# A change to a kernel

A Trainium2 kernel in Tile for eight cores. Each change is traced through the code before it is run; then its result is given, and at the end why.

## The inputs

From the reference program:

~~~python
D_MODEL = 1024
BATCH = 1
SEQ = 256
DEPTH = 2
MLSTM_HEADS = 4
MLSTM_QK_DIM = 64
MLSTM_V_DIM = 128
MLSTM_CONV = 4
MLSTM_CHUNK = 64
DSA_HEADS = 8
DSA_HEAD_DIM = 64
DSA_LATENT = 128
IDX_HEADS = 8
IDX_DIM = 32
IDX_TOPK_MAX = 256
QUERY_BLOCK = 128
REL_BUCKETS = 32
REL_MAX_DIST = 128
D_FF = 2816
N_EXPERTS = 8
TOP_K = 2
D_FF_EXPERT = 3584
MOE_BLOCK = 256
N_DENSE = (DEPTH + 1) // 2
N_MOE = DEPTH // 2
DN_ALPHA = (2 * DEPTH) ** 0.25
DN_BETA = (8 * DEPTH) ** -0.25
LN_EPS = 1e-5
A_QK = 2 * MLSTM_HEADS * MLSTM_QK_DIM
A_V = MLSTM_HEADS * MLSTM_V_DIM
A_GATE = 2 * MLSTM_HEADS
B_Q = DSA_HEADS * DSA_HEAD_DIM
I_Q = IDX_HEADS * IDX_DIM
PROJ_SIZES = (A_QK, A_V, A_V, A_GATE, B_Q, DSA_LATENT, I_Q, IDX_DIM, IDX_HEADS, D_MODEL, D_MODEL)
D_IN_PROJ = sum(PROJ_SIZES)
kernel_name = 'hybrid_mlstm_dsa_moe_deepnorm'
_drawn_inputs = setup_float32
def setup_float32(seed: int = 0) -> dict:
    key = jax.random.key(0)
    ks = jax.random.split(key, 24)
    nrm = lambda k, shape, sc: jax.random.normal(k, shape, jnp.float32) * sc
    D = D_MODEL
    gate_bias = jnp.stack([nrm(ks[3], (DEPTH, MLSTM_HEADS), 0.1),
                           3.0 + nrm(ks[4], (DEPTH, MLSTM_HEADS), 0.5)], axis=1)
    return {
        'x': nrm(ks[0], (BATCH, SEQ, D), 1.0),
        'w_in': nrm(ks[1], (DEPTH, D, D_IN_PROJ), D ** -0.5),
        'mlstm_conv_w': nrm(ks[2], (DEPTH, MLSTM_CONV, A_QK), MLSTM_CONV ** -0.5),
        'mlstm_gate_bias': gate_bias,
        'mlstm_norm_g': 1.0 + nrm(ks[5], (DEPTH, A_V), 0.02),
        'dsa_kv_norm_g': 1.0 + nrm(ks[6], (DEPTH, DSA_LATENT), 0.02),
        'dsa_w_uk': nrm(ks[7], (DEPTH, DSA_HEADS, DSA_HEAD_DIM, DSA_LATENT), DSA_HEAD_DIM ** -0.5),
        'dsa_w_uv': nrm(ks[8], (DEPTH, DSA_HEADS, DSA_LATENT, DSA_HEAD_DIM), DSA_LATENT ** -0.5),
        'rel_bias': nrm(ks[9], (REL_BUCKETS, DSA_HEADS), 0.5),
        'w_branch_a': nrm(ks[10], (DEPTH, A_V, D), A_V ** -0.5 * DN_BETA),
        'w_branch_b': nrm(ks[11], (DEPTH, B_Q, D), B_Q ** -0.5 * DN_BETA),
        'w_out': nrm(ks[12], (DEPTH, D, D), D ** -0.5 * DN_BETA),
        'ln_g': 1.0 + nrm(ks[13], (DEPTH, 2, D), 0.02),
        'ln_b': nrm(ks[14], (DEPTH, 2, D), 0.02),
        'dense_w_gate': nrm(ks[15], (N_DENSE, D, D_FF), D ** -0.5),
        'dense_w_up': nrm(ks[16], (N_DENSE, D, D_FF), D ** -0.5),
        'dense_w_down': nrm(ks[17], (N_DENSE, D_FF, D), D_FF ** -0.5 * DN_BETA),
        'router_w': nrm(ks[18], (N_MOE, D, N_EXPERTS), D ** -0.5),
        'expert_w_gate': nrm(ks[19], (N_MOE, N_EXPERTS, D, D_FF_EXPERT), D ** -0.5),
        'expert_w_up': nrm(ks[20], (N_MOE, N_EXPERTS, D, D_FF_EXPERT), D ** -0.5),
        'expert_w_down': nrm(ks[21], (N_MOE, N_EXPERTS, D_FF_EXPERT, D), D_FF_EXPERT ** -0.5 * DN_BETA),
    }
def setup_float32(seed=0):
    import zlib
    import numpy as np
    out = dict(_drawn_inputs(seed))
    spreads = {}
    factors = {'mlstm_norm_g': 8.0, 'dsa_kv_norm_g': 8.0, 'rel_bias': 2.688}
    for name, (base, spread) in spreads.items():
        noise = np.random.default_rng([zlib.crc32(name.encode()), seed]).standard_normal(out[name].shape)
        drawn = base * np.exp(spread * noise) if base else spread * noise
        out[name] = __import__('jax').numpy.asarray(drawn.astype(out[name].dtype))
    for name, factor in factors.items():
        out[name] = (out[name] * factor).astype(out[name].dtype)
    return out
def setup_inputs():
    return {k: jnp.asarray(v).astype(jnp.bfloat16) for k, v in setup_float32(0).items()}
~~~

## The kernel

This version passes the check below. Parts that the changes do not touch are left out, as marked.

~~~python
import math
import numpy as np
import ml_dtypes
from concourse import mybir
import concourse.bass as bass
from concourse.kernels.custom_comms.mesh import tile_mesh_einops_device, tile_mesh_allgather_device, tile_mesh_reducescatter_device, tile_mesh_alltoall_device
F32 = mybir.dt.float32
F32R = mybir.dt.float32r
BF = mybir.dt.bfloat16
U32 = mybir.dt.uint32
ACT = mybir.ActivationFunctionType
ALU = mybir.AluOpType
AX = mybir.AxisListType
C8 = ("core_a", "core_b", "hbm")
G = [list(range(8))]
ALPHA = (2 * 2) ** 0.25
EPS = 1e-5
# ... lines 18 to 20 left out
CAP = 112
# ... lines 22 to 37 left out
def _bucket_onehot():
    d = np.arange(512, dtype=np.int64)
    dist = 255 - d
    dd = np.maximum(dist, 0)
    lr = (np.log(np.maximum(dd, 1).astype(np.float32) / np.float32(16)) / np.float32(math.log(8.0))).astype(np.float32)
    large = np.minimum(16 + (lr * np.float32(16)).astype(np.int32), 31)
    bk = np.where(dd < 16, dd, large)
# ... lines 45 to 51 left out
def kernel(tc, ins, outs):
    nc = tc.nc
    bf = ml_dtypes.bfloat16
    pid = nc.partition_id()
# ... lines 56 to 62 left out
    cb = np.concatenate([ident_np, bmask.reshape(128, 256), flip_np], 1).astype(bf)
# ... lines 64 to 90 left out
    st = contextlib.ExitStack()
    with st:
        cp = st.enter_context(tc.sbuf_pool(name="const", bufs=1))
        lw = st.enter_context(tc.sbuf_pool(name="lw", bufs=1))
        xp = st.enter_context(tc.sbuf_pool(name="xp", bufs=1))
        wk = st.enter_context(tc.sbuf_pool(name="wk", bufs=1))
# ... lines 97 to 100 left out
        def PS(name="ps", dt=F32, tag="ps"):
            return pp.tile([128, 512 if dt == F32 else 1024], dt, name=tag, tag=tag, bufs={"ps": 6, "pt": 2}[tag])
        def W(shape, dt, name, bufs=1):
            return wk.tile(shape, dt, name=name, tag=name, bufs=bufs)
        def gate_on(d_, after):
            if after is not None:
                tc.add_manual_dep(d_.ins, after.ins.name, mybir.DependencyInfo(mybir.DependencyClass.Sync, mybir.DependencyReason.DATA), reason="prefetch pacing")
            return d_
        def order(i_, d_):
            tc.add_manual_dep(i_.ins, d_.ins.name, mybir.DependencyInfo(mybir.DependencyClass.NoSync, mybir.DependencyReason.DATA), reason="order")
        wz = cp.tile([128, 512], BF, name="wz")
        nc.vector.memset(wz[:], 0.0)
        def warm(k, tag="pt"):
            ps = PS(tag=tag)
            for _ in range(k):
                nc.tensor.matmul(ps[:], lhsT=wz[:, 0:128], rhs=wz[:], start=True, stop=True)
        sched = contextlib.ExitStack()
        sched.enter_context(tc.manual_schedule(engines={PE}))
# ... lines 119 to 133 left out
        identb = cbs[:, 0:128]
# ... lines 135 to 140 left out
        identf = cfs[:, 0:128]
        ONES = cfs[:, 128:256]
        UPPER = cfs[:, 256:384]
        AVG = cfs[:, 384:512]
        SUP = cms[:, 0:128]
        IOTA = cms[:, 128:384]
        IOTA8 = cms[0:32, 384:392]
# ... lines 148 to 153 left out
        def load_layer(l, w, part, after=None, first=None, part2=None):
            def dma(**kw):
                return gate_on(nc.sync.dma_start(**kw), after)
            win = ins["w_in"][l].rearrange("(k p) c -> p k c", p=128)
            def ld(nm, shape, src):
                t = lw.tile(shape, BF, name=nm, tag=nm, bufs=1)
                dma(out=t[:], in_=src)
                w[nm] = t
                return t
            if part == 0:
                ld("wi", [128, 8, 296], win[:, :, O_BC + 128:O_BC + 424])
                if first is not None:
                    first()
            elif part == 1:
                tv = lw.tile([128, 8, 258], BF, name="wt", tag="wt")
                w["wt"] = tv
                wif = lw.tile([128, 8, 8], BF, name="wif", tag="wif")
                dma(out=wif[:], in_=win[:, :, O_IF:O_IF + 8])
                dma(out=tv[:, :, 0:128], in_=win[:, :, bass.ds(head * 128 + O_V, 128)])
                dma(out=tv[:, :, 128:256], in_=win[:, :, O_BC:O_BC + 128])
                nc.gpsimd.tensor_copy(tv[:, :, 256:257], wif[:, :, bass.ds(head, 1)])
                nc.gpsimd.tensor_copy(tv[:, :, 257:258], wif[:, :, bass.ds(head + 4, 1)])
            else:
                if part2 != "rest":
                    tq = lw.tile([128, 8, 128], BF, name="wqk", tag="wqk")
                    w["wqk"] = tq
                    dma(out=tq[:, :, 0:64], in_=win[:, :, bass.ds(head * 64, 64)])
                    dma(out=tq[:, :, 64:128], in_=win[:, :, bass.ds(head * 64 + 256, 64)])
                if part2 == "qk":
                    return
                ld("wbq", [128, 8, 64], win[:, :, bass.ds(pid * 64 + O_BQ, 64)])
                ld("wuk", [64, 128], ins["dsa_w_uk"][l, 0])
                ld("wo", [128, 8, 128], win[:, :, bass.ds(head * 128 + O_O, 128)])
                ld("wga", [128, 8, 128], win[:, :, bass.ds(pid * 128 + O_GA, 128)])
                ld("wgb", [128, 8, 128], win[:, :, bass.ds(pid * 128 + O_GB, 128)])
                ld("wuv", [128, 64], ins["dsa_w_uv"][l, 0])
                ld("wba", [128, 4, 128], ins["w_branch_a"][l].rearrange("(h p) c -> p h c", p=128))
                ld("wbb", [64, 8, 128], ins["w_branch_b"][l].rearrange("(h p) c -> p h c", p=64))
        def load_wout(l, t=None, qs=range(4), after=None):
            if t is None:
                t = ring.tile([128, 8, 1024], BF, name="wout", tag="wout")
            src = ins["w_out"][l].rearrange("(k p) d -> p k d", p=128)
# ... lines 196 to 198 left out
        def make_ik4(w):
            ik4 = lw.tile([128, 8, 4, 32], BF, name="ik4", tag="ik4")
            for j in range(4):
                (nc.gpsimd if j % 2 else nc.vector).tensor_copy(ik4[:, :, j, :], w["wi"][:, :, 256:288])
            w["ik4"] = ik4
# ... lines 204 to 212 left out
        load_layer(0, L, 0, first=first_)
        load_layer(0, L, 2, part2="qk")
        load_layer(0, L, 1)
        load_layer(0, L, 2, part2="rest")
        nc.gpsimd.dma_start(out=vec[64:72, :].rearrange("(l j) (s c) -> (l j) s c", l=2, s=2),
                            in_=ins["mlstm_conv_w"].rearrange("l j (s h c) -> (l j) s h c", s=2, h=4)[:, :, bass.ds(head, 1), :].rearrange("a s o c -> a s (o c)"))
# ... lines 219 to 224 left out
        for b in range(2):
            for k4 in range(2):
                ps = PS("ps", BF)
                for k in range(4):
                    kt = k4 * 4 + k
                    nc.tensor.transpose(ps[:, k * 128:(k + 1) * 128], xn[:, b, kt * 128:(kt + 1) * 128], identb)
                dst = xT[:, b * 128:(b + 1) * 128, k4 * 4:(k4 + 1) * 4]
                src = ps[:, 0:512].rearrange("p (k t) -> p t k", k=4)
                if k4 == 0:
                    nc.vector.tensor_copy(dst, src)
                else:
                    nc.scalar.activation(dst, src, ACT.Copy)
        warm(4)
        make_ik4(L)
        gbf = cp.tile([128, 4], F32, name="gbf")
        nc.gpsimd.tensor_copy(gbf[:], gb[:])
        epst = cp.tile([128, 4], F32, name="epst")
        nc.gpsimd.memset(epst[:, 0:2], EPS)
        nc.gpsimd.memset(epst[:, 2:4], -0.5)
        mhalf = cp.tile([128, 32], F32, name="mhalf")
        nc.gpsimd.memset(mhalf[:], -0.5)
        onesb = cp.tile([1, 128], F32, name="ones1")
        nc.gpsimd.memset(onesb[:], 1.0)
# ... lines 248 to 253 stand in the diff
        hank = cp.tile([128, 2, 256], BF, name="hank")
        dgcs = {}
        bvds = []
        def tables():
            psv = PS("ps", BF)
            nc.tensor.transpose(psv[:, 0:76], vec[:], identb[0:76, 0:76])
            nc.scalar.activation(vecT[:, 0:72], psv[:, 0:72], ACT.Copy)
            nc.scalar.activation(vecT[:, 72:74], psv[:, 72:74], ACT.Copy, scale=0.5)
            nc.scalar.activation(vecT[:, 74:76], psv[:, 74:76], ACT.Copy)
# ... lines 263 to 265 left out
            nc.scalar.activation(bvr[:], psb[0:1, :], ACT.Copy)
            bvd = dp.tile([512], BF, name="bvd")
            nc.scalar.dma_start(out=bvd[:], in_=bvr[:])
            bvds.append(bvd)
        def hankel():
            bvd = bvds[0]
            for b in range(2):
                base = bvd[128 - 128 * b:]
                src = bass.AP(tensor=base.tensor, offset=base.offset, ap=[[1, 128], [1, 256]])
                nc.scalar.dma_start(out=hank[:, b, :], in_=src)
        def make_dgc(l, after):
            dgc = lw.tile([128, 4, 128], F32R, name="dgc", tag="dgc")
            for j in range(4):
                c = 64 + l * 4 + j
                gate_on(nc.gpsimd.tensor_scalar(dgc[:, j, :], identf, vecT[:, c:c + 1], None, ALU.mult), after)
# ... lines 281 to 283 left out
        dd = ring.tile([128, 3, 1024], BF, name="dd", tag="s1")
        load_wout(0, wout, range(1))
        rw = cp.tile([128, 8, 8], BF, name="rw")
        def load_gu(a_, nm_, after):
                gate_on(nc.sync.dma_start(out=dgu[:, a_], in_=ins[nm_][0].rearrange("(k p) f -> p k f", p=128)), after)
        def load_down(after):
            for d_ in (
                nc.sync.dma_start(out=dd[:, 0:2, :], in_=ins["dense_w_down"][0, 0:256, :].rearrange("(f p) d -> p f d", p=128)),
                nc.sync.dma_start(out=dd[0:96, 2, :], in_=ins["dense_w_down"][0, 256:352, :]),
            ):
                gate_on(d_, after)
        def rpow(out, in_):
            n = out.shape[1]
            nc.gpsimd.tensor_tensor(out, in_, epst[:, 0:n], ALU.add)
            nc.gpsimd.tensor_tensor(out, out, epst[:, 2:2 + n], ALU.pow)
        def rhs_all(x, kt):
            return x[:, :, kt]
        def lhs_blk(x, kt, b):
            return x[:, b * 128:(b + 1) * 128, kt]
        e_g = ins["expert_w_gate"][0, 0].rearrange("(k p) f -> p k f", p=128)
        e_u = ins["expert_w_up"][0, 0].rearrange("(k p) f -> p k f", p=128)
        e_d = ins["expert_w_down"][0, 0].rearrange("(c f p) d -> p c f d", p=128, f=2)
        SLOTS = ["s2", "s3", "s4", "s5", "s0", "s1", ((lw, "wi", 2368), (lw, "wt", 2064), (wk, "evac1", 2048)), "wout"]
        chunks = []
# ... lines 308 to 313 stand in the diff
                c, q = divmod(n_piece[0], 3)
                if c >= N_CH:
                    return
                n_piece[0] += 1
                if q == 0:
                    chunks.append([])
                tag = SLOTS[c % len(SLOTS)]
                if isinstance(tag, str):
                    if q == 0:
                        big = ring.tile([128, 3, 2048], BF, name="chunk", tag=tag)
                        chunks[c] = [big[:, i, :] for i in range(3)]
                    t = chunks[c][q]
                else:
                    pool, nm, pad = tag[q]
                    t = pool.tile([128, pad], BF, name="piece", tag=nm)[:, 0:2048]
                    chunks[c].append(t)
                if q < 2:
                    d_ = nc.sync.dma_start(out=t.rearrange("p (k f) -> p k f", k=8), in_=(e_g, e_u)[q][:, :, c * 256:(c + 1) * 256])
                else:
                    d_ = nc.sync.dma_start(out=t.rearrange("p (f d) -> p f d", f=2), in_=e_d[:, c])
                gate_on(d_, after)
        def mixer(l, w, X, hp, wout, mid=lambda a: None):
            with tc.manual_schedule(engines={mybir.EngineType.Activation}):
                return mixer_(l, w, X, hp, wout, mid)
        def mixer_(l, w, X, hp, wout, mid):
            xh = X[0]
            nX = len(X)
# ... lines 341 to 350 left out
            with hi_():
                for s in range(nX):
                    f_ = nc.vector.tensor_copy(own[:, s, :, :], X[s][:, bass.ds(pid * 32, 32), :])
# ... lines 354 to 393 left out
                for r in range(8):
                    src = psc[0:32, 0:256] if r == 0 else sc[:]
# ... lines 396 to 409 left out
            uq = W([128, 260], F32R, "uq")
# ... lines 411 to 482 left out
            i_ = nc.gpsimd.tensor_tensor(th[:], th[:], cvx[:], ALU.mult)
# ... lines 484 to 486 left out
            with hi_():
                pst = PS("ps", BF)
# ... lines 489 to 496 left out
            da = W([128, 2, 128], F32, "da")
# ... lines 498 to 511 left out
            with hi_():
                P = W([128, 2, 256], F32, "P")
# ... lines 514 to 517 left out
                for b in range(2):
                    nk = 128 * (b + 1)
                    for kb in range(b + 1):
                        f_ = nc.tensor.matmul(psL[b][:, kb * 128:(kb + 1) * 128], lhsT=selA[:].rearrange("p r q k -> p (r q) k")[:, b * 128:(b + 1) * 128, kb], rhs=identb, start=False, stop=(kb == b))
# ... lines 522 to 568 left out
            nc.gpsimd.tensor_tensor(emt[:], Mn[:, 1:2], Bc[:, bass.ds(half, 1)], ALU.subtract)
            nc.scalar.activation(emt[:], emt[:], ACT.Exp)
            to = W([128, 128], F32, "to")
            nc.scalar.activation(to[:], pso[:, bass.ds(half * 128, 128)], ACT.Tanh, scale=0.5)
            nc.gpsimd.tensor_scalar(to[:], to[:], 1.0, vecT[:, 72 + l:73 + l], ALU.add, ALU.mult)
            with hi_():
                if not hp:
                    warm(2)
# ... lines 577 to 580 left out
                ol = wk.tile([128, 256], RX, name="ol", tag="ol")
                nc.scalar.activation(ol[:], psO[:, 0:256], ACT.Copy)
            sw = wk.tile([128, 2, 128], RX, name="sw", tag="sw")
            with hi_():
                nc.vector.tensor_tensor(sw[:], wT[:], psS[:, 0:256].rearrange("p (k t) -> p k t", k=2), ALU.mult)
            if not hp:
                warm(1)
            psn = PS()
            for kb in range(2):
                nc.tensor.matmul(psn[:, 0:129], lhsT=sw[:, kb, :], rhs=va[:, kb, :], start=(kb == 0), stop=(kb == 1))
            ns = W([128, 4], F32, "ns")
            bs = W([128, 6], F32, "bs")
            mv = W([128, 2], F32, "mv")
            nc.vector.bn_stats(bs[:], psn[:, 0:128])
            nc.vector.tensor_scalar(ns[:, 3:4], psn[:, 128:129], emt[:], None, ALU.max)
            nc.vector.scalar_tensor_tensor(ns[:, 0:1], psn[:, 128:129], -1.0, ns[:, 3:4], ALU.mult, ALU.max)
            nc.vector.bn_aggr(mv[:], bs[:])
# ... lines 598 to 604 stand in the diff
                nc.tensor.matmul(psy[0:64, 0:256], lhsT=wuv[:], rhs=ol[:], start=True, stop=True)
                ybs = wk.tile([64, nS, 256], BF, name="ybs", tag="ybs")
                nc.scalar.activation(ybs[:, 0, :], psy[0:64, 0:256], ACT.Copy)
                if hp:
                    nc.vector.tensor_tensor(ybs[:, 1, :], psy[0:64, 0:256], ybs[:, 0, :], ALU.subtract)
                ybA = wk.tile([64, 8, nS, 256], BF, name="ybA", tag="ybA")
                tile_mesh_allgather_device(tc, ybA[:], ybs[:], "R p s t -> S p R s t", replica_groups=G)
# ... lines 612 to 614 left out
            if not hp:
                gate1 = branch_gate(1, "wgb")
                warm(3)
            psh = PS()
            nc.tensor.transpose(psh[:, 0:128], hn[:], identf)
            if hp:
                gate1 = branch_gate(1, "wgb")
            yas = wk.tile([128, nS, 128], BF, name="yas", tag="yas")
            if hp:
                ya = W([128, 128], F32, "ya")
                nc.vector.tensor_tensor(ya[:], psh[:, 0:128], to[:], ALU.mult)
                nc.scalar.activation(yas[:, 0, :], ya[:], ACT.Copy)
                nc.vector.tensor_tensor(yas[:, 1, :], ya[:], yas[:, 0, :], ALU.subtract)
            else:
                nc.vector.tensor_tensor(yas[:, 0, :], psh[:, 0:128], to[:], ALU.mult)
            yaA = wk.tile([128, 8, nS, 128], BF, name="yaA", tag="yaA")
            tile_mesh_allgather_device(tc, yaA[:], yas[:], "R p s t -> S p R s t", replica_groups=G, stream="ya")
# ... lines 632 to 637 left out
            for h in range(8):
                for s in range(nS):
                    f_ = nc.tensor.matmul(psBb[:, 0:256], lhsT=w["wbb"][:, h, :], rhs=ybA[:, h, s, :], start=(h == 0 and s == 0), stop=(h == 7 and s == nS - 1))
                    if h == 0 and s == 0:
                        mid("merge", f_)
            nc.vector.scalar_tensor_tensor(mb[:], tg[:, 1, :], 1.0, psBb[:, 0:256], ALU.add, ALU.mult)
            psA = PS()
            for h in range(4):
                for s in range(nS):
                    nc.tensor.matmul(psA[:, 0:256], lhsT=w["wba"][:, h, :], rhs=yaA[:, 2 * h:2 * h + 2, s, :], start=(h == 0 and s == 0), stop=(h == 3 and s == nS - 1))
            nc.vector.scalar_tensor_tensor(ma[:], tg[:, 0, :], 1.0, psA[:, 0:256], ALU.add, ALU.mult)
            mg = wk.tile([128, 8, nS, 32], BF, name="mg", tag="mg")
            mav, mbv = (t[:].rearrange("p (r t) -> p r t", r=8) for t in (ma, mb))
            if hp:
                nc.vector.tensor_tensor(ma[:], ma[:], mb[:], ALU.add)
                nc.scalar.activation(mg[:, :, 0, :], mav, ACT.Copy)
                nc.vector.tensor_tensor(mg[:, :, 1, :], mav, mg[:, :, 0, :], ALU.subtract)
            else:
                nc.vector.tensor_tensor(mg[:, :, 0, :], mav, mbv, ALU.add)
            mgO = wk.tile([128, 8, nS, 32], BF, name="mgO", tag="mgO")
            tile_mesh_alltoall_device(tc, mgO[:].rearrange("p r s t -> p r (s t)"), mg[:].rearrange("p r s t -> p r (s t)"), replica_groups=G)
            warm(6)
            psZ = PS()
            m = nS * 32
            for cb in range(8):
                for kt in range(8):
# ... lines 664 to 711 stand in the diff
        def gather_x(xo, dst):
            xs = W([128, 2, 256], BF, "xs")
            xf = xo[:].rearrange("p t k -> p (t k)")
            nc.scalar.activation(xs[:, 0], xf, ACT.Copy)
            nc.vector.tensor_tensor(xs[:, 1], xf, xs[:, 0], ALU.subtract)
            for s in range(2):
                tile_mesh_allgather_device(tc, dst[s][:].rearrange("p (R t) k -> p R (t k)", R=8), xs[:, s], "R p f -> S p R f", replica_groups=G, stream="x%d" % s)
            return dst
        glu_n = [0]
        def glu_tmp():
            k = glu_n[0] % 2
            glu_n[0] += 1
            tags = (("ma", "ql", "z"), ("mb", "ckT", "zj"))[k]
            return [wk.tile([128, 256], F32, name=nm, tag=t) for nm, t in zip(("th2", "s1", "hf"), tags)]
        def glu(psg, psu, hT, np_, N, lo):
            th, s1, h = glu_tmp()
            nc.scalar.activation(th[0:np_, 0:N], psg, ACT.Tanh, scale=0.5)
            nc.vector.scalar_tensor_tensor(s1[0:np_, 0:N], th[0:np_, 0:N], 1.0, psg, ALU.add, ALU.mult)
            nc.vector.scalar_tensor_tensor(h[0:np_, 0:N], s1[0:np_, 0:N], 0.5, psu, ALU.mult, ALU.mult)
            nc.scalar.activation(hT, h[0:np_, 0:N], ACT.Copy)
            nc.vector.tensor_tensor(lo, h[0:np_, 0:N], hT, ALU.subtract)
        L1 = {}
        wout1 = []
        def mid0(where, f_):
            if where == "sel":
                load_wout(0, wout, range(1, 4), f_)
# ... lines 738 to 745 stand in the diff
                load_small(f_)
                load_pieces(6, f_)
            elif where == "sel":
                load_pieces(2, f_)
            elif where == "merge":
                load_pieces(1, f_)
# ... lines 752 to 758 stand in the diff
        for f in range(3):
            n = fs[f]
            psg = PS()
            psu = PS()
            for (pt, wt) in ((psg, 0), (psu, 1)):
                for s in range(2):
                    for kt in range(8):
                        i = s * 8 + kt
# ... lines 767 to 814 stand in the diff
        xN = wk.tile([128, 2, 1024], BF, name="xN", tag="ybA")
        with tc.high_priority():
            lg = W([32, 8], F32, "lg")
            nc.vector.tensor_copy(lg[:], psR[0:32, 0:8])
            mm = W([32, 8], F32, "mm")
            nc.vector.max(mm[:], lg[:])
            ix = W([32, 8], U32, "ix")
            nc.vector.max_index(ix[:], mm[:], lg[:])
# ... lines 823 to 861 stand in the diff
        def gather_tokens(s0, n, nm):
            xg = wk.tile([128, 8, n], BF, name="xg" + nm, tag="xg" + nm)
            per = 512 // n if n <= 128 else 2
            for k0 in range(0, 8, per):
                kn = min(per, 8 - k0)
                psx = PS()
                for k in range(kn):
                    for j in range(2):
                        nc.tensor.matmul(psx[:, k * n:(k + 1) * n], lhsT=xN[:, j, (k0 + k) * 128:(k0 + k + 1) * 128], rhs=Pm[:, j, s0:s0 + n], start=(j == 0), stop=(j == 1))
                nc.vector.tensor_copy(xg[:, k0:k0 + kn, :], psx[:, 0:kn * n].rearrange("p (k n) -> p k n", n=n))
            return xg
        hTa = [wk.tile([128, 2, 128], BF, name="hTa%d" % i, tag="hTa%d" % i) for i in range(2)]
        for t_ in hTa:
            nc.gpsimd.memset(t_[:, :, CAP:128], 0.0)
        def gate_up(ch, xg, n, hT):
            fn = 2 if 4 * n <= 512 else 1
            for f0 in range(0, 2, fn):
                psg = PS()
                for a in range(2):
                    for fi in range(fn):
                        for kt in range(8):
                            o = kt * 256 + (f0 + fi) * 128
                            nc.tensor.matmul(psg[:, (a * fn + fi) * n:(a * fn + fi + 1) * n], lhsT=ch[a][:, o:o + 128], rhs=xg[:, kt, :], start=(kt == 0), stop=(kt == 7))
# ... lines 885 to 887 left out
                nc.scalar.activation(th[:, 0:m], psg[:, 0:m], ACT.Tanh, scale=0.5)
                nc.vector.scalar_tensor_tensor(s1[:, 0:m], th[:, 0:m], 1.0, psg[:, 0:m], ALU.add, ALU.mult)
                nc.vector.scalar_tensor_tensor(hv, s1[:, 0:m].rearrange("p (f n) -> p f n", n=n), 0.5, psg[:, m:2 * m].rearrange("p (f n) -> p f n", n=n), ALU.mult, ALU.mult)
        def down(ch, hT, psY, first, last, ms):
            for fi in range(2):
                for mi, (m0, mn) in enumerate(ms):
                    for cc in range(2):
                        nc.tensor.matmul(psY[mi][cc][0:mn, :], lhsT=hT[:, fi, m0:m0 + mn], rhs=ch[2][:, fi * 1024 + cc * 512:fi * 1024 + (cc + 1) * 512], start=(first and fi == 0), stop=(last and fi == 1))
        xg = gather_tokens(0, CAP, "a")
        gl = W([128, 2, 2], BF, "gl")
        nc.vector.tensor_copy(gl[:, :, 0], gate[:])
        nc.vector.tensor_tensor(gl[:, :, 1], gate[:], gl[:, :, 0], ALU.subtract)
        def slots(s0, n):
            psg = PS()
            for j in range(2):
                nc.tensor.matmul(psg[0:n, 0:2], lhsT=Pm[:, j, s0:s0 + n], rhs=gl[:, j, :], start=(j == 0), stop=(j == 1))
            g_ = W([128, 2], F32, "g_")
            nc.vector.tensor_copy(g_[0:n, :], psg[0:n, 0:2])
            gs = W([128, 1], F32, "gs")
            nc.vector.tensor_tensor(gs[0:n, :], g_[0:n, 0:1], g_[0:n, 1:2], ALU.add)
            psp2 = PS("ps", BF)
            for j in range(2):
                nc.tensor.transpose(psp2[0:n, j * 128:(j + 1) * 128], Pm[:, j, s0:s0 + n], identb)
            PmT = W([128, 256], BF, "PmT")
            nc.scalar.activation(PmT[0:n, :], psp2[0:n, 0:256], ACT.Copy)
            return gs, PmT
        gs, PmT = slots(0, CAP)
        psY = [[PS(tag="pt"), PS(tag="pt")]]
        for c in range(N_CH + 1):
            if c < N_CH:
                load_pieces(3 * (c + 1) - n_piece[0])
# ... lines 919 to 936 stand in the diff
                    elif c == 0:
                        nc.scalar.activation(dst, src, ACT.Copy)
                    else:
                        nc.vector.tensor_copy(dst, src)
        scatter(ysb, PmT, CAP, False)
        sched.close()
        with tc.If(cntv > CAP):
            n2 = 256 - CAP
            xg2 = gather_tokens(CAP, n2, "b")
            ms = [(0, 128), (128, n2 - 128)]
            psY2 = [[PS(), PS()], [PS(), PS()]]
            for c in range(N_CH):
                t = ring.tile([128, 3, 2048], BF, name="chunk", tag=("s2", "s3", "s4", "s5", "s0", "s1")[c % 6])
                t = [t[:, i, :] for i in range(3)]
                for q in range(2):
                    nc.sync.dma_start(out=t[q].rearrange("p (k f) -> p k f", k=8), in_=(e_g, e_u)[q][:, :, c * 256:(c + 1) * 256])
                nc.sync.dma_start(out=t[2].rearrange("p (f d) -> p f d", f=2), in_=e_d[:, c])
                hT = W([128, 2, n2], BF, "hTb")
                gate_up(t, xg2, n2, hT)
                down(t, hT, psY2, c == 0, c == N_CH - 1, ms)
# ... lines 957 to 972 stand in the diff
~~~

## The check

Each version is built for the chip and then run in the instruction-level simulator with its race detector on. The run must end, and the outputs must be finite and agree with the reference within bounds. A version can fail by a data race, a semaphore race, a deadlock, NaN or inf, wrong values, a read of memory that it has not written, or a refusal by the build. The simulator fills memory that was never written with NaN and refuses most reads of bytes that still belong to an earlier tile. Tile gives a tile its slot at its first write; tiles of one tag take their slots in the order in which the code first writes them, while other ready work may be reordered; a deadlock over slots is found when the kernel is built.

## Change 1, to the kernel above

~~~diff
--- before.py
+++ after.py
@@ -248,6 +248,11 @@
         avgn = cp.tile([128, 2], F32, name="avgn")
         nc.gpsimd.memset(avgn[:, 0:1], -1.0 / 1024.0)
         nc.gpsimd.memset(avgn[:, 1:2], 1.0 / 1024.0)
+        epsc = cp.tile([1, 1], F32, name="epsc")
+        nc.gpsimd.memset(epsc[:], EPS / (ALPHA * ALPHA))
+        onesB = cp.tile([128, 128], BF, name="onesB")
+        nc.gpsimd.memset(onesB[:], 1.0)
+        supB = cp.tile([128, 128], BF, name="supB")
         vecT = cp.tile([128, 76], F32, name="vecT")
         LNG = vecT[:, 0:32].rearrange("p (l a k) -> p l a k", l=2, a=2)
         LNB = vecT[:, 32:64].rearrange("p (l a k) -> p l a k", l=2, a=2)
@@ -308,6 +313,7 @@
         def load_small(after):
             gate_on(nc.sync.dma_start(out=rw[:], in_=ins["router_w"][0].rearrange("(k p) e -> p k e", p=128)), after)
             gate_on(nc.sync.dma_start(out=cms[:], in_=t_cm[:, :]), after)
+            nc.gpsimd.tensor_copy(supB[:], SUP)
         n_piece = [0]
         def load_pieces(k, after=None):
             for _ in range(k):
@@ -598,7 +604,7 @@
             nc.vector.scalar_tensor_tensor(ns[:, 1:2], ns[:, 0:1], EPS, ns[:, 0:1], ALU.mult, ALU.mult)
             nc.vector.tensor_tensor(ns[:, 1:2], ns[:, 1:2], mv[:, 1:2], ALU.add)
             nc.gpsimd.tensor_tensor(ns[:, 2:3], ns[:, 1:2], mhalf[:, 0:1], ALU.pow)
-            hn = W([128, 128], F32, "hn")
+            hn = wk.tile([128, 128], F32, name="hn", tag="da")
             nc.vector.tensor_scalar(hn[:], psn[:, 0:128], mv[:, 0:1], ns[:, 2:3], ALU.subtract, ALU.mult)
             with hi_():
                 psy = PS()
@@ -664,48 +670,65 @@
                     f_ = nc.tensor.matmul(psZ[:, cb * m:(cb + 1) * m], lhsT=(wout[0] if l else wout)[:, kt, cb * 128:(cb + 1) * 128], rhs=mgO[:, kt, :, :], start=(kt == 0), stop=(kt == 7))
             mid("wout", f_)
             return psZ[:, 0:8 * m].rearrange("p (c s t) -> p s t c", c=8, t=32), own
+        def whole(t):
+            return t[:]
+        def toks(h):
+            return lambda t: t[:, 16 * h:16 * h + 16, :]
+        def cols(h):
+            return lambda t: t[:, :, 4 * h:4 * h + 4]
         def layer_norm(parts, xr, coef, l, a, nm, final=False, post=None, stat=None):
             z = W([128, 32, 8], F32, "z")
-            st_ = W([128, 2, 32], F32, "st")
+            st_ = W([128, 32], F32, "st")
+            zj = W([128, 32, 8], F32, "zj")
             cur = xr
-            for p_ in parts:
-                f_ = nc.vector.scalar_tensor_tensor(z[:], p_, coef / ALPHA, cur, ALU.mult, ALU.add)
-                cur = z[:]
+            for p_, piece in parts:
+                f_ = nc.vector.scalar_tensor_tensor(piece(z), p_, coef / ALPHA, piece(cur), ALU.mult, ALU.add)
+                if piece is whole:
+                    cur = z
+                else:
+                    nc.scalar.activation(piece(zj), piece(z), ACT.Square)
             if stat is not None:
                 stat(f_)
-            zj = W([128, 32, 8], F32, "zj")
-            nc.scalar.activation(zj[:], z[:], ACT.Square)
-            nc.vector.tensor_reduce(st_[:, 0, :], z[:], axis=AX.X, op=ALU.add)
+            if parts[0][1] is whole:
+                nc.scalar.activation(zj[:], z[:], ACT.Square)
+            nc.vector.tensor_reduce(st_[:], z[:], axis=AX.X, op=ALU.add)
             psa = PS()
-            warm(6)
-            nc.tensor.matmul(psa[0:32, 64:66], lhsT=st_[:, 0, :], rhs=avgn[:], start=True, stop=True)
+            psm = PS()
+            warm(3)
+            nc.tensor.matmul(psa[0:32, 2:3], lhsT=onesb[0:1, 0:32], rhs=epsc[:], start=True, stop=False)
             for c in range(8):
-                nc.tensor.matmul(psa[0:32, 66:67], lhsT=zj[:, :, c], rhs=avgn[:, 1:2], start=(c == 0), stop=(c == 7))
-            nc.tensor.matmul(psa[:, 0:32], lhsT=AVG, rhs=st_[:, 0, :], start=True, stop=True)
-            warm(6)
-            sa = W([32, 2], F32, "sa")
+                nc.tensor.matmul(psa[0:32, 0:2], lhsT=z[:, :, c], rhs=avgn[:], start=False, stop=False)
+            for c in range(8):
+                nc.tensor.matmul(psa[0:32, 2:3], lhsT=zj[:, :, c], rhs=avgn[:, 1:2], start=False, stop=(c == 7))
+            nc.tensor.matmul(psm[:, 0:32], lhsT=AVG, rhs=st_[:], start=True, stop=True)
+            warm(5)
+            sa = W([32, 4], F32, "sa")
             with tc.high_priority():
-                nc.vector.tensor_copy(sa[:, 0:1], psa[0:32, 64:65])
-                nc.vector.tensor_tensor(sa[:, 1:2], sa[:, 0:1], psa[0:32, 65:66], ALU.mult)
-                nc.vector.scalar_tensor_tensor(sa[:, 1:2], psa[0:32, 66:67], EPS / (ALPHA * ALPHA), sa[:, 1:2], ALU.add, ALU.add)
-                nc.gpsimd.tensor_tensor(sa[:, 1:2], sa[:, 1:2], mhalf[0:32, 0:1], ALU.pow)
+                nc.vector.tensor_copy(sa[:, 0:3], psa[0:32, 0:3])
+                nc.vector.scalar_tensor_tensor(sa[:, 3:4], sa[:, 1:2], sa[:, 0:1], sa[:, 2:3], ALU.mult, ALU.add)
+                nc.gpsimd.tensor_tensor(sa[:, 3:4], sa[:, 3:4], mhalf[0:32, 0:1], ALU.pow)
                 dg = W([32, 32], F32, "dg")
-                nc.vector.tensor_scalar(dg[:], identf[0:32, 0:32], sa[:, 1:2], None, ALU.mult)
+                nc.vector.tensor_scalar(dg[:], identf[0:32, 0:32], sa[:, 3:4], None, ALU.mult)
             psd = PS()
             nc.tensor.matmul(psd[:, 0:32], lhsT=ONES[0:32, :], rhs=dg[:], start=True, stop=True)
             if post is not None:
                 post()
-            def bt(t):
-                return t.unsqueeze(2).broadcast_to([128, 32, 8])
+            def bt(t, n=8):
+                return t.unsqueeze(2).broadcast_to([128, 32, n])
             def bk(t):
-                return t.unsqueeze(1).broadcast_to([128, 32, 8])
-            nc.vector.tensor_tensor(z[:], z[:], bt(psa[:, 0:32]), ALU.subtract)
+                return t.unsqueeze(1).broadcast_to([128, 32, t.shape[1]])
+            nc.vector.tensor_tensor(z[:], z[:], bt(psm[:, 0:32]), ALU.subtract)
             nc.vector.tensor_tensor(z[:], z[:], bk(LNG[:, l, a, :]), ALU.mult)
+            if final:
+                o = []
+                for h in range(2):
+                    hs = slice(4 * h, 4 * h + 4)
+                    t = W([128, 32, 4], BF, "of%d" % h)
+                    nc.vector.tensor_tensor(z[:, :, hs], z[:, :, hs], bt(psd[:, 0:32], 4), ALU.mult)
+                    nc.vector.tensor_tensor(t[:], z[:, :, hs], bk(LNB[:, l, a, hs]), ALU.add)
+                    o.append(t)
+                return o
             nc.vector.tensor_tensor(z[:], z[:], bt(psd[:, 0:32]), ALU.mult)
-            if final:
-                o = W([128, 32, 8], BF, "ofin")
-                nc.vector.tensor_tensor(o[:], z[:], bk(LNB[:, l, a, :]), ALU.add)
-                return o
             xo = xp.tile([128, 32, 8], F32, name=nm, tag={"x1": "xa", "x2": "xb", "x3": "xa"}[nm])
             nc.vector.tensor_tensor(xo[:], z[:], bk(LNB[:, l, a, :]), ALU.add)
             return xo
@@ -738,8 +761,6 @@
             elif where == "wout":
                 load_gu(0, "dense_w_gate", f_)
                 load_gu(1, "dense_w_up", f_)
-                load_layer(1, L1, 0, f_)
-                make_ik4(L1)
         def mid1(where, f_):
             if where == "own":
                 load_wout(1, wout1[0], range(2, 4), f_)
@@ -752,7 +773,7 @@
             elif where == "wout":
                 load_pieces(4, f_)
         pm, own0 = mixer(0, L, [xT], True, wout, mid0)
-        x1 = layer_norm([pm[:, 0], pm[:, 1]], own0[:, 0], 0.5, 0, 0, "x1", post=lambda: warm(14))
+        x1 = layer_norm([(pm[:, 0], whole), (pm[:, 1], whole)], own0[:, 0], 0.5, 0, 0, "x1", post=lambda: warm(12))
         X1 = gather_x(x1, XTs)
         hTs = wk.tile([128, 2, 3, 256], BF, name="hTs", tag="yaA")
         fs = [128, 128, 96]
@@ -767,48 +788,44 @@
                         f_ = nc.tensor.matmul(pt[0:n, 0:256], lhsT=dgu[:, wt, kt, f * 128:f * 128 + n], rhs=rhs_all(X1[s], kt), start=(i == 0), stop=(i == 15))
                         if not wout1:
                             load_down(f_)
+                            load_layer(1, L1, 0, f_)
+                            make_ik4(L1)
                             load_layer(1, L1, 1, f_)
                             load_layer(1, L1, 2, f_)
                             wout1.append(load_wout(1, qs=range(2), after=f_))
             glu(psg[0:n, 0:256], psu[0:n, 0:256], hTs[0:n, 0, f, :], n, 256, hTs[0:n, 1, f, :])
-        red = W([128, 2, 16, 8], F32, "redf")
-        for hf in range(2):
-            ev = wk.tile([128, 8, 16, 8], F32, name="ev", tag="evac%d" % hf)
-            for c4 in range(2):
-                psW = PS()
-                for c in range(4):
-                    i = 0
-                    for f in range(3):
-                        for s in range(2):
-                            rt = hTs[0:fs[f], s, f, :].rearrange("p (S h t) -> p S h t", h=2, t=16)[:, :, hf, :]
-                            nc.tensor.matmul(psW[:, c * 128:(c + 1) * 128], lhsT=dd[0:fs[f], f, (c4 * 4 + c) * 128:(c4 * 4 + c + 1) * 128], rhs=rt, start=(i == 0), stop=(i == 5))
-                            i += 1
-                dst = ev[:, :, :, c4 * 4:(c4 + 1) * 4].rearrange("p S t c -> p (S t) c")
-                src = psW[:].rearrange("p (c m) -> p m c", c=4)
-                if c4 == 0:
-                    nc.scalar.activation(dst, src, ACT.Copy)
-                else:
-                    nc.vector.tensor_copy(dst, src)
-            tile_mesh_einops_device(
-                tc, red[:, hf].rearrange("p t c -> p (t c)"), ev[:].rearrange("p S t c -> p S (t c)"),
-                reduce="R p S n -> S p n", op=ALU.add, replica_groups=G, stream="rs%d" % hf)
-        warm(28)
-        x2 = layer_norm([red[:].rearrange("p h t c -> p (h t) c")], x1[:], 1.0, 0, 1, "x2", post=lambda: warm(14), stat=lambda f_: load_pieces(3, f_))
+        red = [W([128, 16, 8], F32, "redf%d" % h) for h in range(2)]
+        with tc.manual_schedule(engines={mybir.EngineType.Pool}):
+            for hf in range(2):
+                ev = wk.tile([128, 8, 16, 8], F32, name="ev", tag="evac%d" % hf)
+                psW = [PS(), PS()]
+                def dense_down(c4, ff):
+                    for c in range(4):
+                        for f in ff:
+                            for s in range(2):
+                                rt = hTs[0:fs[f], s, f, :].rearrange("p (S h t) -> p S h t", h=2, t=16)[:, :, hf, :]
+                                nc.tensor.matmul(psW[c4][:, c * 128:(c + 1) * 128], lhsT=dd[0:fs[f], f, (c4 * 4 + c) * 128:(c4 * 4 + c + 1) * 128], rhs=rt, start=(c == 0 and f == 0 and s == 0), stop=(c == 3 and f == 2 and s == 1))
+                if hf == 0:
+                    for c4 in range(2):
+                        dense_down(c4, (0, 1))
+                for c4 in range(2):
+                    dense_down(c4, (2,) if hf == 0 else (0, 1, 2))
+                    dst = ev[:, :, :, c4 * 4:(c4 + 1) * 4].rearrange("p S t c -> p (S t) c")
+                    src = psW[c4][:].rearrange("p (c m) -> p m c", c=4)
+                    if c4 == 0:
+                        nc.scalar.activation(dst, src, ACT.Copy)
+                    else:
+                        nc.vector.tensor_copy(dst, src)
+                tile_mesh_einops_device(
+                    tc, red[hf][:].rearrange("p t c -> p (t c)"), ev[:].rearrange("p S t c -> p S (t c)"),
+                    reduce="R p S n -> S p n", op=ALU.add, replica_groups=G, stream="rs%d" % hf)
+        warm(18)
+        x2 = layer_norm([(red[h][:], toks(h)) for h in range(2)], x1, 1.0, 0, 1, "x2", post=lambda: warm(12), stat=lambda f_: load_pieces(3, f_))
         X2 = gather_x(x2, XTs)
         pm, _ = mixer(1, L1, X2, False, wout1, mid1)
-        x3 = layer_norm([pm[:, 0]], x2[:], 0.5, 1, 0, "x3", post=lambda: warm(4))
+        x3 = layer_norm([(pm[:, 0], whole)], x2, 0.5, 1, 0, "x3", post=lambda: warm(4))
         x3b = W([128, 32, 8], BF, "x3b")
         nc.scalar.activation(x3b[:], x3[:], ACT.Copy)
-        def to_natural(xb, nm, after=(None, None)):
-            ps = PS("ps", BF)
-            for kt in range(8):
-                nc.tensor.transpose(ps[0:32, kt * 128:(kt + 1) * 128], xb[:, :, kt], identb)
-            t = W([32, 1024], BF, "nat")
-            for i_, d_ in ((nc.scalar.activation(t[:, 0:512], ps[0:32, 0:512], ACT.Copy), after[0]),
-                           (nc.vector.tensor_copy(t[:, 512:1024], ps[0:32, 512:1024]), after[1])):
-                if d_ is not None:
-                    order(i_, d_)
-            return t
         psR = PS()
         for kt in range(8):
             nc.tensor.matmul(psR[0:32, 0:8], lhsT=x3b[:, :, kt], rhs=rw[:, kt, :], start=(kt == 0), stop=(kt == 7))
@@ -823,39 +840,50 @@
             ixf = W([32, 2], F32, "ixf")
             nc.vector.tensor_copy(ixf[:], ix[:, 0:2])
             dl = W([32, 2], F32, "dl")
-            nc.vector.tensor_tensor(dl[:, 0:1], mm[:, 1:2], mm[:, 0:1], ALU.subtract)
-            fx_ = nc.scalar.activation(dl[:, 1:2], dl[:, 0:1], ACT.Exp)
-            nc.vector.tensor_scalar(dl[:, 0:1], dl[:, 1:2], 1.0, None, ALU.add)
-            nc.vector.reciprocal(dl[:, 0:1], dl[:, 0:1])
-            nc.vector.tensor_tensor(dl[:, 1:2], dl[:, 0:1], dl[:, 1:2], ALU.mult)
+            nc.vector.tensor_tensor(dl[:, 0:1], mm[:, 0:1], mm[:, 1:2], ALU.subtract)
+            nc.scalar.activation(dl[:, 1:2], dl[:, 0:1], ACT.Tanh, scale=0.5)
+            o1 = W([32, 8], F32, "o1")
+            o2 = W([32, 8], F32, "o2")
+            nc.vector.tensor_scalar(o1[:], IOTA8, ixf[:, 0:1], 0.5, ALU.is_equal, ALU.mult)
+            nc.vector.tensor_scalar(o2[:], IOTA8, ixf[:, 1:2], 0.5, ALU.is_equal, ALU.mult)
+            g2 = W([32, 8], F32, "g2")
+            nc.vector.tensor_tensor(g2[:], o1[:], o2[:], ALU.subtract)
+            nc.vector.tensor_tensor(o1[:], o1[:], o2[:], ALU.add)
             ga = W([32, 8], F32, "ga")
-            g2 = W([32, 8], F32, "g2")
-            nc.vector.tensor_scalar(g2[:], IOTA8, ixf[:, 1:2], dl[:, 1:2], ALU.is_equal, ALU.mult)
-            nc.vector.tensor_scalar(ga[:], IOTA8, ixf[:, 0:1], dl[:, 0:1], ALU.is_equal, ALU.mult)
-            fg_ = nc.vector.tensor_tensor(ga[:], ga[:], g2[:], ALU.add)
+            nc.vector.scalar_tensor_tensor(ga[:], g2[:], dl[:, 1:2], o1[:], ALU.mult, ALU.add)
         gA = W([128, 2, 8], F32, "gA")
         tile_mesh_allgather_device(
             tc, gA[:].rearrange("p j e -> p (j e)"), ga[:], "R (i j) e -> S (R i) (j e)",
             sizes={"i": 16, "j": 2}, replica_groups=G, stream="x1")
-        x3n = to_natural(x3b, "x3n", (fx_, fg_))
+        pst = PS("ps", BF)
+        for kt in range(8):
+            nc.tensor.transpose(pst[0:32, kt * 128:(kt + 1) * 128], x3b[:, :, kt], identb)
+        x3n = W([32, 1024], BF, "nat")
+        for h in range(2):
+            nc.scalar.activation(x3n[:, h * 512:(h + 1) * 512], pst[0:32, h * 512:(h + 1) * 512], ACT.Copy)
         tile_mesh_allgather_device(
             tc, xN[:].rearrange("p j d -> p (j d)"), x3n[:], "R (i j) d -> S (R i) (j d)",
             sizes={"i": 16, "j": 2}, replica_groups=G, stream="x0")
         warm(9)
+        msk = W([128, 2], F32, "msk")
+        mskb = W([128, 2], BF, "mskb")
         gate = W([128, 2], F32, "gate")
-        f_ = nc.vector.tensor_copy(gate[:], gA[:, :, bass.ds(pid, 1)])
+        with tc.high_priority():
+            f_ = nc.vector.tensor_scalar(mskb[:], gA[:, :, bass.ds(pid, 1)].rearrange("p j o -> p (j o)"), 0.0, None, ALU.is_gt)
+            nc.vector.tensor_copy(msk[:], mskb[:])
         load_pieces(24 - n_piece[0], f_)
-        msk = W([128, 2], F32, "msk")
-        nc.vector.tensor_scalar(msk[:], gate[:], 0.0, None, ALU.is_gt)
+        nc.gpsimd.tensor_copy(gate[:], gA[:, :, bass.ds(pid, 1)].rearrange("p j o -> p (j o)"))
         psp = PS()
-        nc.tensor.matmul(psp[:, 0:2], lhsT=SUP, rhs=msk[:], start=True, stop=False)
-        nc.tensor.matmul(psp[:, 1:2], lhsT=ONES, rhs=msk[:, 0:1], start=False, stop=True)
-        nc.tensor.matmul(psp[:, 2:4], lhsT=ONES, rhs=msk[:], start=True, stop=True)
+        nc.tensor.matmul(psp[:, 0:2], lhsT=supB[:], rhs=mskb[:], start=True, stop=False)
+        nc.tensor.matmul(psp[:, 1:2], lhsT=onesB[:], rhs=mskb[:, 0:1], start=False, stop=True)
+        nc.tensor.matmul(psp[:, 2:4], lhsT=onesB[:], rhs=mskb[:], start=True, stop=True)
+        warm(4)
         pos = W([128, 4], F32, "pos")
-        nc.vector.tensor_copy(pos[:], psp[:, 0:4])
         Pm = W([128, 2, 256], BF, "Pm")
-        for j in range(2):
-            nc.vector.tensor_scalar(Pm[:, j, :], IOTA, pos[:, j:j + 1], msk[:, j:j + 1], ALU.is_equal, ALU.mult)
+        with tc.high_priority():
+            nc.vector.tensor_copy(pos[:], psp[:, 0:4])
+            for j in range(2):
+                nc.vector.tensor_scalar(Pm[:, j, :], IOTA, pos[:, j:j + 1], msk[:, j:j + 1], ALU.is_equal, ALU.mult)
         cnt = W([1, 1], mybir.dt.int32, "cnt")
         nc.vector.tensor_tensor(cnt[:], pos[0:1, 2:3], pos[0:1, 3:4], ALU.add)
         cntv = nc.values_load(cnt[0:1, 0:1], min_val=0, max_val=256)
@@ -919,18 +947,20 @@
                 gate_up(chunks[c], xg, CAP, hTa[c % 2])
             if c:
                 down(chunks[c - 1], hTa[(c - 1) % 2], psY, c == 1, c == N_CH, [(0, 128)])
-        ysb = wk.tile([128, 1024], BF, name="ysb", tag="yaA")
-        nc.scalar.activation(ysb[0:CAP, 0:512], psY[0][0][0:CAP, :], ACT.Copy, scale=gs[0:CAP, :])
-        nc.vector.tensor_scalar(ysb[0:CAP, 512:1024], psY[0][1][0:CAP, :], gs[0:CAP, :], None, ALU.mult)
-        ev = wk.tile([128, 8, 16, 2, 8], BF, name="ev", tag="evac0")
+        ysb = [wk.tile([128, 512], BF, name="ysb%d" % c, tag=("yaA", "P")[c]) for c in range(2)]
+        for h in range(2):
+            hs = slice(256 * h, 256 * h + 256)
+            nc.scalar.activation(ysb[0][0:CAP, hs], psY[0][0][0:CAP, hs], ACT.Copy, scale=gs[0:CAP, :])
+            nc.vector.tensor_scalar(ysb[1][0:CAP, hs], psY[0][1][0:CAP, hs], gs[0:CAP, :], None, ALU.mult)
+        evs = [wk.tile([128, 8, 16, 2, 4], BF, name="ev%d" % h, tag="evac%d" % h) for h in range(2)]
         def scatter(ysb, PmT, n, add):
             for c2 in range(4):
                 psZ = PS()
                 for c in range(2):
                     cb = c2 * 2 + c
-                    nc.tensor.matmul(psZ[:, c * 256:(c + 1) * 256], lhsT=ysb[0:n, cb * 128:(cb + 1) * 128], rhs=PmT[0:n, :], start=True, stop=True)
+                    nc.tensor.matmul(psZ[:, c * 256:(c + 1) * 256], lhsT=ysb[cb // 4][0:n, (cb % 4) * 128:(cb % 4 + 1) * 128], rhs=PmT[0:n, :], start=True, stop=True)
                 for c in range(2):
-                    dst = ev[:, :, :, :, c2 * 2 + c].rearrange("p R i j -> p R j i")
+                    dst = evs[c2 // 2][:, :, :, :, c2 % 2 * 2 + c].rearrange("p R i j -> p R j i")
                     src = psZ[:, c * 256:(c + 1) * 256].rearrange("p (j R i) -> p R j i", j=2, R=8)
                     if add:
                         nc.vector.tensor_tensor(dst, src, dst, ALU.add)
@@ -957,16 +987,26 @@
             for mi, (m0, mn) in enumerate(ms):
                 gs2, PmT2 = slots(CAP + m0, mn)
                 for c in range(2):
-                    nc.vector.tensor_scalar(ysb[0:mn, c * 512:(c + 1) * 512], psY2[mi][c][0:mn, :], gs2[0:mn, :], None, ALU.mult)
+                    nc.vector.tensor_scalar(ysb[c][0:mn, :], psY2[mi][c][0:mn, :], gs2[0:mn, :], None, ALU.mult)
                 scatter(ysb, PmT2, mn, True)
-        redb = W([128, 32, 8], BF, "redb")
-        tile_mesh_reducescatter_device(
-            tc, redb[:].rearrange("p t c -> p (t c)"), ev[:].rearrange("p S i j c -> p S (i j c)"),
-            "R p S n -> S p n", replica_groups=G)
-        of = layer_norm([redb[:]], x3[:], 1.0, 1, 1, "xo", final=True)
-        on = to_natural(of, "on")
-        oA = wk.tile([128, 2, 1024], BF, name="oA", tag="yaA")
-        tile_mesh_allgather_device(
-            tc, oA[:].rearrange("p j d -> p (j d)"), on[:], "R (i j) d -> S (R i) (j d)",
-            sizes={"i": 16, "j": 2}, replica_groups=G)
-        nc.sync.dma_start(out=outs[0][0].rearrange("(p j) d -> p j d", j=2), in_=oA[:])
+        redb = [W([128, 32, 4], BF, "redb%d" % h) for h in range(2)]
+        with tc.manual_schedule(engines={mybir.EngineType.Pool}):
+            for h in range(2):
+                tile_mesh_einops_device(
+                    tc, redb[h][:].rearrange("p t c -> p (t c)"), evs[h][:].rearrange("p S i j c -> p S (i j c)"),
+                    reduce="R p S n -> S p n", op=ALU.add, replica_groups=G, stream="rs%d" % h)
+        of = layer_norm([(redb[h][:], cols(h)) for h in range(2)], x3, 1.0, 1, 1, "xo", final=True)
+        for h in range(2):
+            pst = PS("ps", BF)
+            for kt in range(4):
+                nc.tensor.transpose(pst[0:32, kt * 128:(kt + 1) * 128], of[h][:, :, kt], identb)
+            on = wk.tile([32, 512], BF, name="on%d" % h, tag=("nat", "uq")[h])
+            if h == 0:
+                nc.scalar.activation(on[:], pst[0:32, 0:512], ACT.Copy)
+            else:
+                nc.vector.tensor_copy(on[:], pst[0:32, 0:512])
+            oA = wk.tile([128, 2, 512], BF, name="oA%d" % h, tag=("yaA", "ybA")[h])
+            tile_mesh_allgather_device(
+                tc, oA[:].rearrange("p j d -> p (j d)"), on[:], "R (i j) d -> S (R i) (j d)",
+                sizes={"i": 16, "j": 2}, replica_groups=G, stream="x%d" % h)
+            nc.sync.dma_start(out=outs[0][0].rearrange("(p j) d -> p j d", j=2)[:, :, h * 512:(h + 1) * 512], in_=oA[:])
~~~

### Trace

1. Hunks in order.
 - Constants: `epsc`, `onesB`, `supB` join pool const.
 - `load_small`: a Pool copy `SUP` to `supB`.
 - `hn` moves to tag "da".
 - `layer_norm`: parts become (AP, piece) pairs; `psm` is a new bank; sums go through `psa` columns 0 to 2; the final form splits in two.
 - `mid0`: `load_layer(1, L1, 0)` and `make_ik4` move to the first dense matmul.
 - Dense down: `psW` pairs, partial groups, `red` split, Pool order fixed.
 - Router: tanh gates, bf16 mask, `supB`/`onesB` operands.
 - Tail: `ysb`, `evs`, `redb`, `of`, `on`, `oA` in halves over tags yaA, P, evac0/1, nat, uq, ybA and streams rs0/1, x0/1.

2. Sources of the new constants. `epsc` and `onesB` are memset in full. `supB` is written only in `load_small`, called from a mid hook whose neighbour is `load_pieces(6, f_)`, so before the router. The copy follows the `cms` DMA in program order, hence carries its dependency. `onesb` (1x128 F32) and `onesB` are different names; the K=1 matmul uses the former and its memset is printed.

3. Does `psa` accumulate correctly with one start? `psa[0:32, 2:3]` with `start=True` clears the bits of the whole bank on quadrant 0 and sets column 2. The Trainium skill's PSUM page says a matmul without the first flag overwrites where the bit is clear. At c=0 `psa[0:32, 0:2]` finds columns 0 and 1 clear and overwrites; c=1 to 7 add. Column 2 starts at eps/alpha², then eight `zj` terms add, stop at c=7. `psm` is another tile, so its start cannot clear these bits.
 Values: sa0 = -mean, sa1 = mean, sa2 = E[z²]+eps; `sa[:,1]*sa[:,0]+sa[:,2]` is var+eps, to the power -0.5. That matches the old formula.

4. Pieces. For x1 both are `whole`: the second trip has cur = z and reads z[:], then Square over the whole. For x2, trip h=0 writes tokens 0:16 of z and zj from `red[0]` [128,16,8]; trip h=1 tokens 16:32; cur stays x1. For the last norm, `cols(0)` and `cols(1)` take 0:4 and 4:8 of the last axis with `redb` [128,32,4]. All 256 elements of z and zj are written before the reduce. `own0[:, 0]` takes `t[:]` as an AP. In the final part `bk(LNB[:, l, a, hs])` has shape[1]=4 and broadcasts to [128,32,4], equal to `of` and to `bt(...,4)`. Closed by shape.

5. PSUM slots: "ps" has 6. A norm holds psa, psm, psd: 3. The dense part holds up to psg/psu of f=2 plus two `psW`, then two more for hf=1; the glu pairs end without needing any `psW`. No cycle: PE order is psg/psu first, then `psW`. The warm calls in the last norm take "pt" after the `ysb` copies free `psY`.

6. Dense groups. hf=0: `dense_down(0,(0,1))`, then c4=1, then f=2 for each. Start only at c=0, f=0, s=0, the first matmul in that bank; c=1 to 3 write disjoint 128-column ranges with clear bits and overwrite at f=0, s=0, then add through f=1 and f=2. Stop falls at c=3, f=2, s=1, the last one. hf=1 runs (0,1,2) with c outer: start is again first and stop last. All outputs have M=128, so every quadrant is covered. Contraction rows are 128, 128, 96, same on both operands. The closure reads the current `hf` and `psW`, since it is called inside its own trip.

7. Moved load. `load_layer(1, L1, 0, f_)` writes tag "wi", whose layer-0 readers ended in mixer 0; layer-1 `wi` and `ik4` are read in mixer 1, later. The next "wi" tenant is chunk 6, after `load_pieces(24 - n_piece[0], f_)`. In code order the tag goes layer 0, layer 1, piece.

8. Tag evac1 now has dense `ev`, chunk 6's third piece, then `evs[1]`. Could that block? Counts of pieces: 3+6+2+1+4=16, so the 24 call loads pieces 16 to 23, chunk 6 being 18 to 20. Its last read is `down(chunks[6])` at c=7; `evs[1]` is first written after c=14. SLOTS index 6 would return at chunk 14, but N_CH=3584/256=14 ends at 13. No cycle.

9. Other shared slots. `ysb[1]` 1024 B in P (2048 B), after both mixers. `on1` 1024 B in uq (1040 B). `oA0` 2048 B in yaA follows `ysb[0]`, also written in the If; `oA1` in ybA follows `xN`, read by `gather_tokens` in the If. `hn` 512 B in da (1024 B); the readers of `da` are left out, but `da` is written well before `wT` feeds `sw` and `psn`, on which `hn` depends.

10. Space: added epsc 32, onesB 256, supB 256, o1 32, o2 32, mskb 32 = 640 B. Removed hn 512 and half of st 128 = 640 B. The splits of redf, redb and ofin keep their sums. Net zero.

11. Router. Top weight is 0.5+0.5·tanh(d/2), second 0.5-0.5·tanh(d/2), with d = mm0-mm1: the two-way softmax. `g2` reads o1 before the in-place add. Unselected experts give exactly 0. The mask is 0/1, exact in bf16; `psp` sums are fp32. `supB`, `onesB`, `mskb` are all bf16. The rearrange "p j o -> p (j o)" merges j with a unit dim; that the builder merges such a dim is not shown. Pool reads SBUF only.

12. Tail maps. cb = 2·c2+c; `ysb[cb // 4]` column block cb%4, `evs[c2 // 2]` index c2%2·2+c = cb%4. The collective flattens (i j c) to (t c) as before, per half. Output halves go to columns h·512. In the If, `ysb[c][0:mn]` and add into `evs` use the same split.

13. Pool order around the einops calls: rs0 then rs1 on each core alike, and nothing in rs0 needs rs1. The internals and stream reuse with bf16 are not shown; the pattern string equals the replaced reduce-scatter's, and x0/x1 are already reused by other calls.

14. No fault followed to failure. The riskiest new access is the shared `psa` bank with one start, closed by the clear-bits overwrite rule; next is `evs[1]` on evac1, closed by chunk 6's last use at c=7. Remaining doubt lies in the unit-dim rearrange and the collective internals. The forecast is a pass.

Verdict before the run: it passes the check (chance of passing: 77 in 100).

### Result

The version passed the check.

## Why change 1 passed

A near version deadlocked:

~~~text
concourse.bass_interp.DeadlockException: Deadlock detected!
Tile ysb1_2553 (needed by I-2555, InstTensorScalarPtr from kernel.py::954) is waiting for a slot of tag 'ybA' of pool 'wk' (bufs=1); all of that tag's slots are held by xN_1780.
If the tiles on a line above must be live at the same time, raise bufs= for their tag or give some of them another tag.
~~~

From that version to this one (the hunks that bear on the fault; 3 others are left out):

~~~diff
--- before.py
+++ after.py
@@ -948,5 +948,5 @@
             if c:
                 down(chunks[c - 1], hTa[(c - 1) % 2], psY, c == 1, c == N_CH, [(0, 128)])
-        ysb = [wk.tile([128, 512], BF, name="ysb%d" % c, tag=("yaA", "ybA")[c]) for c in range(2)]
+        ysb = [wk.tile([128, 512], BF, name="ysb%d" % c, tag=("yaA", "P")[c]) for c in range(2)]
         for h in range(2):
             hs = slice(256 * h, 256 * h + 256)
~~~

The easiest place to break was slot reuse in the tail. `ysb` is now two tiles. The second is first written by `nc.vector.tensor_scalar(ysb[1][0:CAP, hs], ...)`, before `with tc.If(cntv > CAP)`. Inside that If, `xg2 = gather_tokens(CAP, n2, "b")` still reads `xN` as `lhsT=xN[:, j, ...]`, and `xN` holds the only slot of tag "ybA". `ysb[1]` is in turn written and read again inside the If.

The near version gave `ysb[1]` the tag "ybA". Its message says `ysb1_2553` waits for that slot, held by `xN_1780`. The write needs `xN` released, but `xN` has a reader that the code places later, in the If. With bufs=1 that wait cannot end. The message states the slot conflict; that the If's gather is the late reader is read from the code.

This version writes `tag=("yaA", "P")[c]`. The printed tenant of "P" is `P = W([128, 2, 256], F32, "P")`, made in the mixer; no printed line touches it after the mixers. "P" has 2048 bytes per partition and `ysb[1]` needs 1024. `oA1` does use "ybA", but is first written after the If, when `xN` has no reader left.

The trace in hindsight. The forecast was right. Step 9 decided it: it put `ysb[1]` in P "after both mixers" and noted that `xN` is read by `gather_tokens` in the If. It did not join the two into the slot question, and step 14 ranked the `psa` bank and `evs[1]` first, so the real risk was closed only in passing. Steps 7 and 9 leaned on left-out mixer lines for the readers of "wi" and "da"; steps 11 and 13 left the unit-dim rearrange and the collectives' internals open. The pass settles those doubts for the build and the simulator only; the chip was not run.

To carry over. When a tile is split and a half gets another tag with bufs=1, find the last reader of that tag's current tenant, later If arms included, and check that the code places it before the new tile's first write.
